# A change to a kernel

A Trainium2 kernel in Tile. Each change is traced through the code before it is run; then its result is given, and at the end why.

## The inputs

From the reference program:

~~~python
D_MODEL = 2048
BATCH = 1
SEQ = 512
DEPTH = 1
GRID_W = 64
MIX_DIM = D_MODEL
CONV_DIM = MIX_DIM // 2
NA_HEADS = 16
NA_HEAD_DIM = 64
NA_DIM = NA_HEADS * NA_HEAD_DIM
CONV_K = 31
WIN_H = 8
WIN_W = 16
IN_COLS = 2 * CONV_DIM + 3 * NA_DIM
D_FF = 5632
FFN_K = 3
EPS = 1e-6
kernel_name = "hybrid_conformer_conv_natten_convffn"
_drawn_inputs = setup_inputs
def setup_inputs(seed: int = 0) -> dict:
    key = jax.random.key(seed)
    ks = jax.random.split(key, 18)
    L = DEPTH
    def nrm(k, shape, scale):
        return jax.random.normal(k, shape, jnp.float32) * scale
    return {
        "x": nrm(ks[0], (BATCH, SEQ, D_MODEL), 1.0),
        "attn_norm_g": 1.0 + nrm(ks[1], (L, D_MODEL), 0.02),
        "w_in": nrm(ks[2], (L, D_MODEL, IN_COLS), D_MODEL ** -0.5),
        "conv_dw_w": nrm(ks[3], (L, CONV_K, CONV_DIM), CONV_K ** -0.5),
        "conv_dw_b": nrm(ks[4], (L, CONV_DIM), 0.02),
        "conv_ln_g": 1.0 + nrm(ks[5], (L, CONV_DIM), 0.02),
        "conv_ln_b": nrm(ks[6], (L, CONV_DIM), 0.02),
        "rpb": nrm(ks[7], (L, NA_HEADS, 2 * WIN_H - 1, 2 * WIN_W - 1), 0.1),
        "conv_out_g": 1.0 + nrm(ks[8], (L, CONV_DIM), 0.02),
        "na_out_g": 1.0 + nrm(ks[9], (L, NA_DIM), 0.02),
        "w_out": nrm(ks[10], (L, MIX_DIM, D_MODEL), MIX_DIM ** -0.5),
        "ffn_norm_g": 1.0 + nrm(ks[11], (L, D_MODEL), 0.02),
        "w_up": nrm(ks[12], (L, D_MODEL, 2 * D_FF), D_MODEL ** -0.5),
        "ffn_dw_w": nrm(ks[13], (L, FFN_K, 2 * D_FF), FFN_K ** -0.5),
        "ffn_dw_b": nrm(ks[14], (L, 2 * D_FF), 0.02),
        "w_down": nrm(ks[15], (L, D_FF, D_MODEL), D_FF ** -0.5),
        "final_norm_g": 1.0 + nrm(ks[16], (D_MODEL,), 0.02),
    }
def setup_inputs(seed=0):
    import zlib
    import numpy as np
    out = dict(_drawn_inputs(seed))
    spreads = {}
    factors = {'conv_dw_b': 2.711,
     'conv_ln_g': 4.234,
     'conv_ln_b': 4.912,
     'conv_out_g': 5.575,
     'na_out_g': 5.259,
     'ffn_norm_g': 5.03,
     'ffn_dw_b': 5.051,
     'final_norm_g': 2.902}
    for name, (base, spread) in spreads.items():
        noise = np.random.default_rng([zlib.crc32(name.encode()), seed]).standard_normal(out[name].shape)
        drawn = base * np.exp(spread * noise) if base else spread * noise
        out[name] = __import__('jax').numpy.asarray(drawn.astype(out[name].dtype))
    for name, factor in factors.items():
        out[name] = (out[name] * factor).astype(out[name].dtype)
    return out
~~~

## The kernel

This version passes the check below.

~~~python
from contextlib import ExitStack, contextmanager
import numpy as np
import concourse.bass as bass
import concourse.tile as tile
from concourse import mybir
from concourse.masks import make_identity
from concourse._compat import with_exitstack
F32 = mybir.dt.float32
F32R = mybir.dt.float32r
AF = mybir.ActivationFunctionType
ALU = mybir.AluOpType
AX = mybir.AxisListType
P = 128
D = 2048
S = 512
GW = 64
CONV = 1024
HEADS = 16
DH = 64
NA = 1024
CK = 31
WH = 8
WW = 16
FF = 5632
EPS = 1e-6
KD = D // P
NC_ = CONV // P
NP_ = HEADS // 2
NF = FF // P
U = 8
PAD = CK // 2
KW = 32
BLK = 16
NB = GW // BLK
KC0 = [0, 8, 24, 32]
H = S // 2
CH = 4
NCH = NF // CH
NT = 79
NR = 9
NEG = -1.0e30
ORDER = "aaaqqaqaaaqqaqqq"
NORM_AT = 5
PCOLS = [("g1", KD), ("dww", NC_ * CK), ("dwb", NC_), ("lng", NC_), ("lnb", NC_), ("cog", NC_),
         ("nag", NC_), ("g2", KD), ("fww", 2 * NF * 3), ("fwb", 2 * NF), ("g3", KD)]
POFF = {}
_o = 0
for _n, _w in PCOLS:
    POFF[_n] = _o
    _o += _w
NPAR = _o
@with_exitstack
def layer(ctx: ExitStack, tc: tile.TileContext, xT, w_in, w_out, w_up, w_down, par, tab, out):
    nc = tc.nc
    consts = ctx.enter_context(tc.tile_pool(name="consts", bufs=1))
    wpool = ctx.enter_context(tc.tile_pool(name="w", bufs=3))
    tp = ctx.enter_context(tc.tile_pool(name="t", bufs=NT))
    sm = ctx.enter_context(tc.tile_pool(name="sm", bufs=2))
    dram = ctx.enter_context(tc.tile_pool(name="dram", bufs=1, space=bass.MemoryType.DRAM))
    psm = ctx.enter_context(tc.tile_pool(name="psm", bufs=3, space=bass.MemoryType.PSUM))
    psa = ctx.enter_context(tc.tile_pool(name="psa", bufs=1, space=bass.MemoryType.PSUM))
    @contextmanager
    def shifted(by):
        at = tc.cur_priority
        tc.cur_priority = max(at + by, 0)
        yield
        tc.cur_priority = at + (tc.cur_priority - max(at + by, 0))
    def t2(name, dt=F32):
        return tp.tile([P, S], dt, tag="t2k", name=name)
    def t4(shape, name):
        return wpool.tile(shape, F32, tag="raw", name=name, bufs=NR)
    prm = consts.tile([P, NPAR], F32, name="prm")
    nc.sync.dma_start(prm, par)
    def pc(name, i):
        o = POFF[name] + i
        return prm[:, o:o + 1]
    ones = consts.tile([P, P], F32, name="ones")
    nc.vector.memset(ones, 1.0)
    ident = consts.tile([P, P], F32, name="ident")
    make_identity(nc, ident)
    def raw_unit(src, n):
        raw = t4([P, U * P], "raw")
        return raw, nc.sync.dma_start(raw[:, :n], src)
    def parts(raw, n):
        hi = wpool.tile([P, U * P], F32R, tag="whi", name="whi")
        lo = wpool.tile([P, U * P], F32R, tag="wlo", name="wlo")
        i = nc.scalar.activation(hi[:, :n], raw[:, :n], AF.Copy)
        j = nc.vector.tensor_sub(lo[:, :n], raw[:, :n], hi[:, :n].bitcast(F32))
        return hi, lo, i, j
    def unit(src, n):
        return parts(raw_unit(src, n)[0], n)[:2]
    def mm3(ps, w, wk, mh, ml, start, stop):
        hi, lo = w[:2]
        a = slice(wk * P, (wk + 1) * P)
        nc.tensor.matmul(ps, hi[:, a], mh, start=start, stop=False)
        nc.tensor.matmul(ps, hi[:, a], ml, start=False, stop=False)
        return nc.tensor.matmul(ps, lo[:, a], mh, start=False, stop=stop)
    steps = []
    def tick(behind):
        while steps:
            try:
                with tc.issue_after(behind.ins):
                    next(steps[0])
                return
            except StopIteration:
                steps.pop(0)
    def split(src, g, name):
        h, l = t2(name + "h", F32R), t2(name + "l", F32R)
        nc.scalar.activation(h, src, AF.Copy, scale=g)
        nc.vector.scalar_tensor_tensor(l, src, g, h.bitcast(F32), op0=ALU.mult, op1=ALU.subtract)
        return h, l
    def sum_sq(acc, src, first, to=slice(0, S)):
        if first:
            nc.scalar.activation(acc, src, AF.Square)
        else:
            q = t2("sq")[:, to]
            nc.scalar.activation(q, src, AF.Square)
            nc.vector.tensor_add(acc, acc, q)
    def rsqrt_steps(acc, n, name, to=slice(0, S), keep=True):
        m = (to.stop - to.start) // P
        ps = psa.tile([P, 2, S], F32, tag="sc", name="st")[:, 0]
        for i in range(m):
            nc.tensor.matmul(ps[:, i:i + 1], acc[:, to.start + i * P:to.start + (i + 1) * P], ones[:, 0:1],
                             start=True, stop=True)
        v, r, y = (sm.tile([P, S // P], F32, tag="rs" + c, name="rs" + c)[:, :m] for c in "vry")
        nc.vector.tensor_scalar(v, ps[:, :m], 1.0 / n, EPS, op0=ALU.mult, op1=ALU.add)
        nc.scalar.activation(r, v, AF.Sqrt)
        nc.vector.reciprocal(r, r)
        nc.vector.tensor_mul(y, v, r)
        nc.vector.tensor_mul(y, y, r)
        nc.vector.tensor_scalar(y, y, -0.5, 1.5, op0=ALU.mult, op1=ALU.add)
        nc.vector.tensor_mul(y, y, r)
        dg = t2("dg")
        for i in range(m):
            nc.vector.tensor_scalar(dg[:, i * P:(i + 1) * P], ident, y[:, i:i + 1], None, op0=ALU.mult)
        yield
        ps = psa.tile([P, 2, S], F32, tag="sc", name="st")[:, 0]
        nc.tensor.matmul(ps[:, :m * P], ones, dg[:, :m * P], start=True, stop=True)
        if not keep:
            return ps[:, :m * P]
        res = t2(name)
        nc.scalar.activation(res[:, to], ps[:, :m * P], AF.Copy)
        return res
    def rsqrt_of(*a, **k):
        g = rsqrt_steps(*a, **k)
        while True:
            try:
                next(g)
            except StopIteration as e:
                return e.value
    xs, x1, early = [], [], []
    acc1 = t2("acc1")
    pin = tc.keep_in_program_order
    first = [w_in[n, :, u * U * P:(u + 1) * U * P] for u in range(KD // U) for n in (NC_, 0)]
    for k in range(KD):
        x1.append(t2("x"))
        last = pin(nc.sync.dma_start(x1[k], xT[k]))
        h, l = t2("xh", F32R), t2("xl", F32R)
        pin(nc.scalar.activation(h, x1[k], AF.Copy, scale=pc("g1", k)))
        pin(nc.vector.scalar_tensor_tensor(l, x1[k], pc("g1", k), h.bitcast(F32), op0=ALU.mult, op1=ALU.subtract))
        xs.append((h, l))
        if k in (0, 2, 6, 15):
            raw, i = raw_unit(first[len(early)], U * P)
            pin(i)
            w = parts(raw, U * P)
            pin(w[2])
            pin(w[3])
            early.append(w[:2])
    early = [early[0], early[2], early[1], early[3]]
    rstd, late = [], []
    def stats1():
        for k in range(KD):
            sum_sq(acc1, x1[k], k == 0)
        for _ in range(3):
            yield
        rstd.append((yield from rsqrt_steps(acc1, D, "rstd1")))
    steps.append(stats1())
    def project(n):
        ps = psm.tile([P, S], F32, tag="mm", name="pj")
        for u in range(KD // U):
            w = early.pop(0) if early else unit(w_in[n, :, u * U * P:(u + 1) * U * P], U * P)
            for k in range(U):
                kk = u * U + k
                m = mm3(ps, w, k, xs[kk][0], xs[kk][1], kk == 0, kk == KD - 1)
            tick(m)
            while late:
                late.pop()()
        return ps
    ys, ypair = [], []
    def glu(i):
        pg, pv = project(NC_ + i), project(i)
        late.append(lambda: gated(i, pg, pv))
    def gated(i, pg, pv):
        g = t2("gate")
        nc.vector.tensor_mul(g, pg, rstd[0])
        nc.scalar.activation(g, g, AF.Sigmoid)
        nc.vector.tensor_mul(g, g, rstd[0])
        h = t2("ch")
        nc.vector.tensor_mul(h, pv, g)
        with shifted(600):
            if i % 2 == 0:
                ypair.append(t4([P, 2, S], "y"))
            y = ypair[-1][:, i % 2]
            o = POFF["dww"] + i * CK
            nc.vector.tensor_scalar(y, h, prm[:, o + PAD:o + PAD + 1], pc("dwb", i), op0=ALU.mult, op1=ALU.add)
            for j in range(CK):
                if j != PAD:
                    a, b = max(PAD - j, 0), S + min(PAD - j, 0)
                    nc.vector.scalar_tensor_tensor(y[:, a:b], h[:, a + j - PAD:b + j - PAD], prm[:, o + j:o + j + 1],
                                                   y[:, a:b], op0=ALU.mult, op1=ALU.add)
            ys.append(y)
    def group_a():
        acc = t2("acc")
        nc.vector.tensor_add(acc, ys[0], ys[1])
        for i in range(2, NC_):
            nc.vector.tensor_add(acc, acc, ys[i])
        ps = psa.tile([P, 2, S], F32, tag="sc", name="st")[:, 0]
        nc.tensor.matmul(ps, ones, acc, start=True, stop=True)
        mu = t2("mu")
        nc.vector.tensor_scalar(mu, ps, 1.0 / CONV, None, op0=ALU.mult)
        acc = t2("acc")
        for i in range(NC_):
            nc.vector.tensor_sub(ys[i], ys[i], mu)
            sum_sq(acc, ys[i], i == 0)
        r = rsqrt_of(acc, CONV, "rln")
        acc = t2("acc")
        for i in range(NC_):
            nc.vector.tensor_mul(ys[i], ys[i], r)
            nc.scalar.activation(ys[i], ys[i], AF.Silu, scale=pc("lng", i), bias=pc("lnb", i))
            sum_sq(acc, ys[i], i == 0)
        r = rsqrt_of(acc, CONV, "ra")
        for i in range(NC_):
            nc.vector.tensor_mul(ys[i], ys[i], r)
    aos = []
    acc_na = t2("accna")
    def grid(t, c0, w):
        return t.rearrange("p (r c) -> p r c", c=GW)[:, :, c0:c0 + w]
    def qkv(p):
        got = []
        for j, nm in enumerate("qkv"):
            ps = project(2 * NC_ + j * NP_ + p)
            if nm == "q":
                t = t2(nm)
                by = "p (r b c) -> p r b c"
                nc.vector.tensor_mul(t.rearrange("p (b r c) -> p r b c", b=NB, r=WH),
                                     ps.rearrange(by, b=NB, r=WH), rstd[0].rearrange(by, b=NB, r=WH))
            elif nm == "k":
                t = t2(nm)
                nc.vector.tensor_mul(t, ps, rstd[0])
            else:
                t = [t2("vw").rearrange("p (b k) -> p b k", b=2) for _ in range(NB // 2)]
                for b in range(NB):
                    nc.vector.tensor_mul(t[b // 2][:, b % 2].rearrange("p (r c) -> p r c", c=KW), grid(ps, KC0[b], KW),
                                         grid(rstd[0], KC0[b], KW))
            got.append(t)
        return got
    def attend(p, q, k, v):
        hps = [slice(j * DH, (j + 1) * DH) for j in range(2)]
        vt = []
        for half in range(2):
            ps = psa.tile([P, 4, P], F32, tag="tr", name="trv", bufs=2)
            for c in range(4):
                nc.tensor.transpose(ps[:, c, :], v[half][:, c // 2, c % 2 * P:(c % 2 + 1) * P], ident)
            t = t2("vt").rearrange("p (c k) -> p c k", c=4)
            nc.scalar.activation(t, ps, AF.Copy)
            vt.append(t)
        po = psa.tile([P, S], F32, tag="po", name="po")
        soft = []
        def scores(b0):
            both = psa.tile([P, 2, 2, 2 * P], F32, tag="sc", name="sc")
            for i in range(2):
                b = b0 + i
                for j, hp in enumerate(hps):
                    m = nc.tensor.matmul(both[:, j, i, :], q[hp, b * P:(b + 1) * P], grid(k, KC0[b], KW)[hp],
                                         start=True, stop=True)
                    if i or j:
                        pin(m)
            for j in range(2):
                tb = t2("tab").rearrange("p (i k) -> p i k", i=2)
                i = nc.sync.dma_start(tb, tab[2 * p + j][:, b0 // 2:b0 // 2 + 2])
                if p == 0:
                    pin(i)
                s = t2("s").rearrange("p (i k) -> p i k", i=2)
                nc.vector.scalar_tensor_tensor(s, both[:, j], DH ** -0.5, tb, op0=ALU.mult, op1=ALU.add)
                nm = sm.tile([P, 2], F32, tag="nm", name="nm")
                nc.vector.tensor_reduce(nm, s, axis=AX.X, op=ALU.max, negate=True)
                su = sm.tile([P, 2], F32, tag="su", name="su")
                for i in range(2):
                    nc.scalar.activation(s[:, i], s[:, i], AF.Exp, bias=nm[:, i:i + 1], accum_out=su[:, i:i + 1])
                nc.vector.reciprocal(su, su)
                for i in range(2):
                    nc.scalar.activation(s[:, i], s[:, i], AF.Copy, scale=su[:, i:i + 1])
                soft.append(s)
        pts = []
        def turn():
            pts.clear()
            for j in range(2):
                s = soft.pop(0)
                ps = psa.tile([P, 4, P], F32, tag="tr", name="trp", bufs=2)
                for i in range(2):
                    for ch in range(2):
                        m = nc.tensor.transpose(ps[:, 2 * i + ch, :], s[:, i, ch * P:(ch + 1) * P], ident)
                        if i or j or ch:
                            pin(m)
                pt = t2("pt").rearrange("p (c k) -> p c k", c=4)
                nc.scalar.activation(pt, ps, AF.Copy)
                pts.append(pt)
        def values(b0):
            for i in range(2):
                b = b0 + i
                for ch in range(2):
                    for j in (1, 0):
                        hp = hps[j]
                        m = nc.tensor.matmul(grid(po, b * BLK, BLK)[hp], vt[b // 2][:, 2 * (b % 2) + ch, hp],
                                             pts[j][:, 2 * i + ch, :], start=(ch == 0), stop=(ch == 1))
                        if (i, ch, j) != (0, 0, 1):
                            pin(m)
        yield
        scores(0)
        yield
        yield
        scores(2)
        turn()
        yield
        values(0)
        yield
        turn()
        yield
        values(2)
        ao = t2("ao")
        nc.scalar.activation(ao, po, AF.Copy)
        aos.append(ao)
        sum_sq(acc_na, ao, p == 0)
        yield
    p, n = -1, 0
    for step in ORDER:
        if step == "a":
            if n < 2:
                with tc.issue_after(last.ins):
                    glu(n)
            else:
                glu(n)
            n += 1
            continue
        p += 1
        steps.append(attend(p, *qkv(p)))
        if p == NORM_AT:
            with shifted(50):
                group_a()
    x2 = []
    for d in range(KD):
        xk = t2("x2")
        nc.sync.dma_start(xk, xT[d])
        x2.append(xk)
    def out_half(half, m, after=None):
        for d in range(KD):
            w = unit(w_out[half, d], U * P)
            ps = psm.tile([P, S], F32, tag="mm", name="po2")
            for k in range(U):
                i = mm3(ps, w, k, m[k][0], m[k][1], k == 0, k == U - 1)
            nc.vector.tensor_add(x2[d], x2[d], ps)
            tick(i)
            if after:
                after(d)
    ma = [split(ys[i], pc("cog", i), "ma") for i in range(NC_)]
    mb = []
    def norm_b():
        r = yield from rsqrt_steps(acc_na, NA, "rna")
        for i in range(NP_):
            nc.vector.tensor_mul(aos[i], aos[i], r)
            mb.append(split(aos[i], pc("nag", i), "mb"))
    steps.append(norm_b())
    out_half(0, ma)
    assert not steps
    acc2 = t2("acc2")
    xd = [dram.tile([P, S], F32, name=f"x2d{d}") for d in range(KD)]
    comb = [[] for _ in range(7)]
    def halves(src, c):
        t = t2("xc", F32R)
        nc.scalar.activation(t[:, :H], src, AF.Copy)
        nc.vector.tensor_sub(t[:, H:], src, t[:, :H].bitcast(F32))
        comb[c].append((t[:, :H], t[:, H:]))
    def after(d):
        nc.sync.dma_start(xd[d], x2[d])
        sum_sq(acc2, x2[d], d == 0)
        if d % 2 == 0:
            return
        b = []
        for i in (d - 1, d):
            t = t2("b")
            nc.scalar.activation(t, x2[i], AF.Copy, scale=pc("g2", i))
            b += [t[:, :H], t[:, H:]]
        b11, b12, b21, b22 = b
        t = t2("t")
        t1, t2_ = t[:, :H], t[:, H:]
        nc.vector.tensor_sub(t1, b11, b12)
        nc.vector.scalar_tensor_tensor(t2_, b22, -1.0, t1, op0=ALU.mult, op1=ALU.subtract)
        t = t2("t")
        t3, t4_ = t[:, :H], t[:, H:]
        nc.vector.tensor_sub(t3, b22, b12)
        nc.vector.scalar_tensor_tensor(t4_, t2_, -1.0, b21, op0=ALU.mult, op1=ALU.subtract)
        for c, f in enumerate((b11, t1, t2_, b21, t3, b22, t4_)):
            halves(f, c)
    out_half(1, mb, after)
    rstd2 = []
    def stats2():
        rstd2.append((yield from rsqrt_steps(acc2, D, "rstd2")))
    steps.append(stats2())
    def up(f):
        a11, a21, a22, a12 = (raw_unit(w_up[f, q], U * P)[0] for q in range(4))
        def product(c, w):
            w = parts(w, U * P)
            ps = (psa.tile([P, S], F32, tag="po", name="pu") if c == 6 else
                  psm.tile([P, S], F32, tag="mm", name="pu"))[:, :H]
            for k in range(U):
                m = mm3(ps, w, k, *comb[c][k], k == 0, k == U - 1)
            tick(m)
            return ps
        add = nc.vector.tensor_add
        uu, vv = t2("u"), t2("v")
        u, t, u2 = uu[:, :H], uu[:, H:], vv[:, :H]
        g, v = t2("g"), t2("vl")
        nc.scalar.activation(u, product(0, a11), AF.Copy)
        s_ = t4([P, U * P], "ws")
        add(s_, a21, a22)
        nc.scalar.activation(t, product(1, s_), AF.Copy)
        add(s_, s_, a11)
        add(u2, u, product(2, s_))
        add(t, t, u2)
        add(g[:, :H], u, product(3, a12))
        add(a21, a21, a11)
        ps = product(4, a21)
        add(u2, u2, ps)
        add(v[:, H:], t, ps)
        add(s_, s_, a12)
        add(g[:, H:], t, product(5, s_))
        add(v[:, :H], u2, product(6, a22))
        return g, v
    def conv3(a, n):
        y = t2("uy")
        o = POFF["fww"] + 3 * n
        nc.scalar.activation(y, a, AF.Identity, scale=prm[:, o + 1:o + 2], bias=pc("fwb", n))
        nc.vector.scalar_tensor_tensor(y[:, 1:], a[:, :S - 1], prm[:, o:o + 1], y[:, 1:], op0=ALU.mult, op1=ALU.add)
        nc.vector.scalar_tensor_tensor(y[:, :S - 1], a[:, 1:], prm[:, o + 2:o + 3], y[:, :S - 1],
                                       op0=ALU.mult, op1=ALU.add)
        return y
    def hidden(f):
        g, v = up(f)
        nc.vector.tensor_mul(g, g, rstd2[0])
        nc.vector.scalar_tensor_tensor(v, v, -1.0, rstd2[0], op0=ALU.mult, op1=ALU.mult)
        g, v = conv3(g, f), conv3(v, NF + f)
        nc.scalar.activation(g, g, AF.Silu)
        nc.vector.tensor_mul(g, g, v)
        return g
    def in_two(g):
        h, l = t2("hh", F32R), t2("hl", F32R)
        nc.scalar.activation(h, g, AF.Copy)
        nc.vector.tensor_sub(l, g, h.bitcast(F32))
        return h, l
    def down(f0, hs, ds):
        n = len(hs)
        for d0 in range(ds.start, ds.stop, U // n):
            w = unit(w_down[:, (f0 * KD + d0 * n) * P:(f0 * KD + d0 * n + U) * P], U * P)
            for d in range(d0, d0 + U // n):
                ps = psa.tile([P, S], F32, tag="tr", name="pd", bufs=2)
                for k in range(n):
                    mm3(ps, w, (d - d0) * n + k, *hs[k], k == 0, k == n - 1)
                t = t2("pdc")
                nc.scalar.activation(t, ps, AF.Copy)
                nc.gpsimd.dma_start(xd[d], t, accum_op=ALU.add)
    pend = None
    for c in range(NCH):
        hs = []
        for i in range(CH):
            hs.append(hidden(c * CH + i))
            at = [0, 4, 8, 12, 16] if c < NCH - 1 else [0, 0, 4, 8, 16]
            if pend is not None:
                down(*pend, slice(at[i], at[i + 1]))
        pend = (c * CH, [in_two(h) for h in hs])
    f0, hs = pend
    n = CH
    x2 = []
    for d in range(KD):
        xk = t2("x2")
        nc.sync.dma_start(xk, xd[d])
        x2.append(xk)
    ws = []
    for d0 in range(0, KD, 2):
        raw, _ = raw_unit(w_down[:, (f0 * KD + d0 * n) * P:(f0 * KD + (d0 + 2) * n) * P], 2 * n * P)
        for i in range(2):
            h, l = t2("dh", F32R), t2("dl", F32R)
            o = slice(i * n * P, (i + 1) * n * P)
            nc.scalar.activation(h, raw[:, o], AF.Copy)
            nc.vector.tensor_sub(l, raw[:, o], h.bitcast(F32))
            ws.append((h, l))
    def finish(d, r, to):
        nc.vector.scalar_tensor_tensor(x2[d][:, to], x2[d][:, to], pc("g3", d), r, op0=ALU.mult, op1=ALU.mult)
        nc.sync.dma_start(out[d, :, to], x2[d][:, to])
    done = None
    for t0 in range(0, S, S // 2):
        to = slice(t0, t0 + S // 2)
        acc3 = t2("acc3")
        for d in range(KD):
            ps = psm.tile([P, S], F32, tag="mm", name="pd")[:, to]
            for k in range(n):
                mm3(ps, ws[d], k, hs[k][0][:, to], hs[k][1][:, to], k == 0, k == n - 1)
            nc.vector.tensor_add(x2[d][:, to], x2[d][:, to], ps)
            sum_sq(acc3[:, to], x2[d][:, to], d == 0, to=to)
            if done is not None:
                finish(d, *done)
        done = (rsqrt_of(acc3, D, "rstd3", to=to, keep=False), to)
    for d in range(KD):
        finish(d, *done)
def _cols(a):
    return np.asarray(a).reshape(-1, P).T
def _units(w):
    k, n = w.shape
    return w.reshape(k // P, P, n // P, P).transpose(2, 1, 0, 3).reshape(n // P, P, k)
def kernel(**inputs):
    import concourse.bacc as bacc
    from concourse.bass_utils import run_bass_kernel_spmd
    a = {n: np.asarray(v) for n, v in inputs.items()}
    xT = np.ascontiguousarray(a["x"][0].T).reshape(KD, P, S)
    w_in = np.ascontiguousarray(_units(a["w_in"][0]))
    wo = a["w_out"][0]
    w_out = np.stack([_units(wo[:CONV]), _units(wo[CONV:])])
    w_up = _units(a["w_up"][0])
    wd = a["w_down"][0]
    w_down = np.concatenate([_units(wd[f * P:(f + CH) * P]).transpose(1, 0, 2).reshape(P, -1)
                             for f in range(0, NF, CH)], axis=1)
    wu = w_up.reshape(2, NF, P, KD // 2, 2, P).transpose(1, 0, 4, 2, 3, 5).reshape(NF, 4, P, U * P)
    w_up = np.ascontiguousarray(wu[:, [0, 2, 3, 1]])
    par = np.concatenate([
        _cols(a["attn_norm_g"][0]),
        a["conv_dw_w"][0].T.reshape(NC_, P, CK).transpose(1, 0, 2).reshape(P, -1),
        _cols(a["conv_dw_b"][0]), _cols(a["conv_ln_g"][0]), _cols(a["conv_ln_b"][0]),
        _cols(a["conv_out_g"][0]), _cols(a["na_out_g"][0]), _cols(a["ffn_norm_g"][0]),
        a["ffn_dw_w"][0].T.reshape(2 * NF, P, 3).transpose(1, 0, 2).reshape(P, -1),
        _cols(a["ffn_dw_b"][0]), _cols(a["final_norm_g"])], axis=1)
    rpb = a["rpb"][0]
    qr, qc = np.divmod(np.arange(P), BLK)
    kr, kc = np.divmod(np.arange(2 * P), KW)
    tab = np.full((HEADS, 3, P, 2 * P), NEG, rpb.dtype)
    for kind, b in ((0, 0), (1, 1), (2, 3)):
        c = b * BLK + qc[:, None]
        k = KC0[b] + kc[None, :]
        start = np.clip(c - WW // 2, 0, GW - WW)
        q_, k_ = np.nonzero((k >= start) & (k < start + WW))
        tab[:, kind, q_, k_] = rpb[:, kr[k_] - qr[q_] + WH - 1, (k - c)[q_, k_] + WW - 1]
    tab = np.ascontiguousarray(tab.transpose(0, 2, 1, 3))
    arrays = {"xT": xT, "w_in": w_in, "w_out": w_out, "w_up": w_up, "w_down": w_down,
              "par": np.ascontiguousarray(par), "tab": tab}
    nc = bacc.Bacc("TRN2", target_bir_lowering=False, num_devices=1, dynamic_dma_scratch_size=1024)
    args = [nc.dram_tensor(f"in_{n}", v.shape, mybir.dt.from_np(v.dtype), kind="ExternalInput").ap()
            for n, v in arrays.items()]
    out = nc.dram_tensor("out_T", (KD, P, S), F32, kind="ExternalOutput").ap()
    with tile.TileContext(nc) as tc:
        layer(tc, *args, out)
    r = run_bass_kernel_spmd(nc, [{f"in_{n}": v for n, v in arrays.items()}], core_ids=[0])
    return np.asarray(r.results[0]["out_T"]).reshape(D, S).T[None]
~~~

## The check

Each version is built for the chip and then run in the instruction-level simulator with its race detector on. The run must end, and the outputs must be finite and agree with the reference within bounds. A version can fail by a data race, a semaphore race, a deadlock, NaN or inf, wrong values, a read of memory that it has not written, or a refusal by the build. The simulator fills memory that was never written with NaN and refuses most reads of bytes that still belong to an earlier tile. Tile gives a tile its slot at its first write; tiles of one tag take their slots in the order in which the code first writes them, while other ready work may be reordered; a deadlock over slots is found when the kernel is built.

## Change 1, to the kernel above

~~~diff
--- before.py
+++ after.py
@@ -38,9 +38,11 @@
 NCH = NF // CH
 NT = 79
 NR = 9
+AHEAD = 0
 NEG = -1.0e30
 ORDER = "aaaqqaqaaaqqaqqq"
-NORM_AT = 5
+NORM_AT = 6
+RA_AFTER = 5
 PCOLS = [("g1", KD), ("dww", NC_ * CK), ("dwb", NC_), ("lng", NC_), ("lnb", NC_), ("cog", NC_),
          ("nag", NC_), ("g2", KD), ("fww", 2 * NF * 3), ("fwb", 2 * NF), ("g3", KD)]
 POFF = {}
@@ -95,15 +97,24 @@
         nc.tensor.matmul(ps, hi[:, a], mh, start=start, stop=False)
         nc.tensor.matmul(ps, hi[:, a], ml, start=False, stop=False)
         return nc.tensor.matmul(ps, lo[:, a], mh, start=False, stop=stop)
-    steps = []
+    steps, asteps = [], []
     def tick(behind):
-        while steps:
-            try:
-                with tc.issue_after(behind.ins):
-                    next(steps[0])
-                return
-            except StopIteration:
-                steps.pop(0)
+        for todo in (steps, asteps):
+            while todo:
+                try:
+                    with tc.issue_after(behind.ins):
+                        next(todo[0])
+                    break
+                except StopIteration:
+                    todo.pop(0)
+    plan, made = [], []
+    def weights():
+        at = weights.at
+        weights.at += 1
+        while len(made) < min(at + 1 + AHEAD, len(plan)):
+            made.append(plan[len(made)]())
+        return made[at]
+    weights.at = 0
     def split(src, g, name):
         h, l = t2(name + "h", F32R), t2(name + "l", F32R)
         nc.scalar.activation(h, src, AF.Copy, scale=g)
@@ -166,7 +177,18 @@
             pin(w[2])
             pin(w[3])
             early.append(w[:2])
-    early = [early[0], early[2], early[1], early[3]]
+    for i in (0, 2, 1, 3):
+        plan.append(lambda i=i: early[i])
+    a_, q_ = iter(range(NC_)), iter(range(NP_))
+    for step in ORDER:
+        i = next(a_ if step == "a" else q_)
+        for n in ((NC_ + i, i) if step == "a" else (2 * NC_ + j * NP_ + i for j in range(3))):
+            for u in range(KD // U):
+                plan.append(lambda n=n, u=u: unit(w_in[n, :, u * U * P:(u + 1) * U * P], U * P))
+    del plan[4:8]
+    for half in range(2):
+        for d in range(KD):
+            plan.append(lambda half=half, d=d: unit(w_out[half, d], U * P))
     rstd, late = [], []
     def stats1():
         for k in range(KD):
@@ -178,7 +200,7 @@
     def project(n):
         ps = psm.tile([P, S], F32, tag="mm", name="pj")
         for u in range(KD // U):
-            w = early.pop(0) if early else unit(w_in[n, :, u * U * P:(u + 1) * U * P], U * P)
+            w = weights()
             for k in range(U):
                 kk = u * U + k
                 m = mm3(ps, w, k, xs[kk][0], xs[kk][1], kk == 0, kk == KD - 1)
@@ -209,11 +231,13 @@
                     nc.vector.scalar_tensor_tensor(y[:, a:b], h[:, a + j - PAD:b + j - PAD], prm[:, o + j:o + j + 1],
                                                    y[:, a:b], op0=ALU.mult, op1=ALU.add)
             ys.append(y)
+    ma, ra = [], []
     def group_a():
         acc = t2("acc")
         nc.vector.tensor_add(acc, ys[0], ys[1])
         for i in range(2, NC_):
             nc.vector.tensor_add(acc, acc, ys[i])
+        yield
         ps = psa.tile([P, 2, S], F32, tag="sc", name="st")[:, 0]
         nc.tensor.matmul(ps, ones, acc, start=True, stop=True)
         mu = t2("mu")
@@ -222,15 +246,19 @@
         for i in range(NC_):
             nc.vector.tensor_sub(ys[i], ys[i], mu)
             sum_sq(acc, ys[i], i == 0)
-        r = rsqrt_of(acc, CONV, "rln")
+        yield
+        yield
+        r = yield from rsqrt_steps(acc, CONV, "rln")
         acc = t2("acc")
         for i in range(NC_):
             nc.vector.tensor_mul(ys[i], ys[i], r)
             nc.scalar.activation(ys[i], ys[i], AF.Silu, scale=pc("lng", i), bias=pc("lnb", i))
+            ma.append(split(ys[i], pc("cog", i), "ma"))
+        for i in range(NC_):
             sum_sq(acc, ys[i], i == 0)
-        r = rsqrt_of(acc, CONV, "ra")
-        for i in range(NC_):
-            nc.vector.tensor_mul(ys[i], ys[i], r)
+        for _ in range(RA_AFTER):
+            yield
+        ra.append((yield from rsqrt_steps(acc, CONV, "ra")))
     aos = []
     acc_na = t2("accna")
     def grid(t, c0, w):
@@ -345,33 +373,37 @@
         p += 1
         steps.append(attend(p, *qkv(p)))
         if p == NORM_AT:
-            with shifted(50):
-                group_a()
+            asteps.append(group_a())
     x2 = []
     for d in range(KD):
         xk = t2("x2")
         nc.sync.dma_start(xk, xT[d])
         x2.append(xk)
-    def out_half(half, m, after=None):
+    def out_half(m, read):
         for d in range(KD):
-            w = unit(w_out[half, d], U * P)
+            w = weights()
             ps = psm.tile([P, S], F32, tag="mm", name="po2")
             for k in range(U):
                 i = mm3(ps, w, k, m[k][0], m[k][1], k == 0, k == U - 1)
-            nc.vector.tensor_add(x2[d], x2[d], ps)
             tick(i)
-            if after:
-                after(d)
-    ma = [split(ys[i], pc("cog", i), "ma") for i in range(NC_)]
-    mb = []
+            read(d, ps)
+    mb, wait = [], []
     def norm_b():
         r = yield from rsqrt_steps(acc_na, NA, "rna")
         for i in range(NP_):
             nc.vector.tensor_mul(aos[i], aos[i], r)
             mb.append(split(aos[i], pc("nag", i), "mb"))
+    def read_a(d, ps):
+        wait.append((d, ps))
+        while ra and wait:
+            d, ps = wait.pop(0)
+            t = t2("oa")
+            nc.vector.tensor_mul(t, ps, ra[0])
+            nc.vector.tensor_add(x2[d], x2[d], t)
     steps.append(norm_b())
-    out_half(0, ma)
-    assert not steps
+    assert len(ma) == NC_
+    out_half(ma, read_a)
+    assert not steps and not asteps and not wait
     acc2 = t2("acc2")
     xd = [dram.tile([P, S], F32, name=f"x2d{d}") for d in range(KD)]
     comb = [[] for _ in range(7)]
@@ -380,7 +412,8 @@
         nc.scalar.activation(t[:, :H], src, AF.Copy)
         nc.vector.tensor_sub(t[:, H:], src, t[:, :H].bitcast(F32))
         comb[c].append((t[:, :H], t[:, H:]))
-    def after(d):
+    def after(d, ps):
+        nc.vector.tensor_add(x2[d], x2[d], ps)
         nc.sync.dma_start(xd[d], x2[d])
         sum_sq(acc2, x2[d], d == 0)
         if d % 2 == 0:
@@ -401,40 +434,60 @@
         nc.vector.scalar_tensor_tensor(t4_, t2_, -1.0, b21, op0=ALU.mult, op1=ALU.subtract)
         for c, f in enumerate((b11, t1, t2_, b21, t3, b22, t4_)):
             halves(f, c)
-    out_half(1, mb, after)
     rstd2 = []
     def stats2():
         rstd2.append((yield from rsqrt_steps(acc2, D, "rstd2")))
+    def factors(f):
+        def make(c):
+            if c == 0:
+                a[:] = [raw_unit(w_up[f, q], U * P)[0] for q in range(4)] + [t4([P, U * P], "ws")]
+            a11, a21, a22, a12, s_ = a
+            if c == 1:
+                add(s_, a21, a22)
+            elif c == 2:
+                add(s_, s_, a11)
+            elif c == 4:
+                add(a21, a21, a11)
+            elif c == 5:
+                add(s_, s_, a12)
+            return parts((a11, s_, s_, a12, a21, s_, a22)[c], U * P)[:2]
+        a = []
+        return [lambda c=c: make(c) for c in range(7)]
+    add = nc.vector.tensor_add
+    def down_units(c, i):
+        at = [0, 4, 8, 12, 16] if c < NCH - 1 else [0, 0, 4, 8, 16]
+        return range(at[i], at[i + 1], U // CH) if c else ()
+    def down_weights(f0, d0):
+        return w_down[:, (f0 * KD + d0 * CH) * P:(f0 * KD + d0 * CH + U) * P]
+    for c in range(NCH):
+        for i in range(CH):
+            plan.extend(factors(c * CH + i))
+            for d0 in down_units(c, i):
+                plan.append(lambda c=c, d0=d0: unit(down_weights((c - 1) * CH, d0), U * P))
+    out_half(mb, after)
     steps.append(stats2())
     def up(f):
-        a11, a21, a22, a12 = (raw_unit(w_up[f, q], U * P)[0] for q in range(4))
-        def product(c, w):
-            w = parts(w, U * P)
+        def product(c):
+            w = weights()
             ps = (psa.tile([P, S], F32, tag="po", name="pu") if c == 6 else
                   psm.tile([P, S], F32, tag="mm", name="pu"))[:, :H]
             for k in range(U):
                 m = mm3(ps, w, k, *comb[c][k], k == 0, k == U - 1)
             tick(m)
             return ps
-        add = nc.vector.tensor_add
         uu, vv = t2("u"), t2("v")
         u, t, u2 = uu[:, :H], uu[:, H:], vv[:, :H]
         g, v = t2("g"), t2("vl")
-        nc.scalar.activation(u, product(0, a11), AF.Copy)
-        s_ = t4([P, U * P], "ws")
-        add(s_, a21, a22)
-        nc.scalar.activation(t, product(1, s_), AF.Copy)
-        add(s_, s_, a11)
-        add(u2, u, product(2, s_))
+        nc.scalar.activation(u, product(0), AF.Copy)
+        nc.scalar.activation(t, product(1), AF.Copy)
+        add(u2, u, product(2))
         add(t, t, u2)
-        add(g[:, :H], u, product(3, a12))
-        add(a21, a21, a11)
-        ps = product(4, a21)
+        add(g[:, :H], u, product(3))
+        ps = product(4)
         add(u2, u2, ps)
         add(v[:, H:], t, ps)
-        add(s_, s_, a12)
-        add(g[:, H:], t, product(5, s_))
-        add(v[:, :H], u2, product(6, a22))
+        add(g[:, H:], t, product(5))
+        add(v[:, :H], u2, product(6))
         return g, v
     def conv3(a, n):
         y = t2("uy")
@@ -457,14 +510,13 @@
         nc.scalar.activation(h, g, AF.Copy)
         nc.vector.tensor_sub(l, g, h.bitcast(F32))
         return h, l
-    def down(f0, hs, ds):
-        n = len(hs)
-        for d0 in range(ds.start, ds.stop, U // n):
-            w = unit(w_down[:, (f0 * KD + d0 * n) * P:(f0 * KD + d0 * n + U) * P], U * P)
-            for d in range(d0, d0 + U // n):
+    def down(hs, ds):
+        for d0 in ds:
+            w = weights()
+            for d in range(d0, d0 + U // CH):
                 ps = psa.tile([P, S], F32, tag="tr", name="pd", bufs=2)
-                for k in range(n):
-                    mm3(ps, w, (d - d0) * n + k, *hs[k], k == 0, k == n - 1)
+                for k in range(CH):
+                    mm3(ps, w, (d - d0) * CH + k, *hs[k], k == 0, k == CH - 1)
                 t = t2("pdc")
                 nc.scalar.activation(t, ps, AF.Copy)
                 nc.gpsimd.dma_start(xd[d], t, accum_op=ALU.add)
@@ -473,11 +525,11 @@
         hs = []
         for i in range(CH):
             hs.append(hidden(c * CH + i))
-            at = [0, 4, 8, 12, 16] if c < NCH - 1 else [0, 0, 4, 8, 16]
-            if pend is not None:
-                down(*pend, slice(at[i], at[i + 1]))
-        pend = (c * CH, [in_two(h) for h in hs])
-    f0, hs = pend
+            if c == NCH - 1 and i == CH - 1:
+                hs = [in_two(h) for h in hs]
+            down(pend, down_units(c, i))
+        pend = hs if c == NCH - 1 else [in_two(h) for h in hs]
+    hs = pend
     n = CH
     x2 = []
     for d in range(KD):
@@ -486,7 +538,7 @@
         x2.append(xk)
     ws = []
     for d0 in range(0, KD, 2):
-        raw, _ = raw_unit(w_down[:, (f0 * KD + d0 * n) * P:(f0 * KD + (d0 + 2) * n) * P], 2 * n * P)
+        raw, _ = raw_unit(down_weights(NF - CH, d0), U * P)
         for i in range(2):
             h, l = t2("dh", F32R), t2("dl", F32R)
             o = slice(i * n * P, (i + 1) * n * P)
~~~

### Trace

1. Hunks, in order.
 - Constants: `AHEAD = 0`, `NORM_AT` 5 to 6, `RA_AFTER = 5`.
 - `tick` serves two lists, `steps` and `asteps`, one `next` each per call.
 - `weights()` takes units from `plan` into `made` (tags `raw`, `whi`, `wlo`, `ws`).
 - `plan` is filled for `w_in` and `w_out`; `project` calls `weights()`.
 - `group_a` becomes a generator with yields; it builds `ma` (tag `t2k`) before the "ra" normalisation, and leaves the factor in `ra`.
 - `out_half(m, read)` moves the reading of `ps` (PSUM tag `mm`) into a callback; `read_a` delays it until `ra` exists (new tile "oa", tag `t2k`).
 - `after` now also adds `ps` into `x2[d]`.
 - `factors`, `down_units`, `down_weights` and the shortened `up` and `down` move weight building into the plan; the last chunk calls `in_two` earlier.

2. Plan order for `w_in`. `first` lists (u0, NC_), (u0, 0), (u1, NC_), (u1, 0), so `early` taken as 0, 2, 1, 3 gives NC_ u0, NC_ u1, 0 u0, 0 u1. The loop over `ORDER` makes 8·2·2 + 8·3·2 = 80 entries after those four. Its first four entries, plan indices 4 to 7, repeat the same units, and `del plan[4:8]` removes exactly them. That leaves 80 entries against 80 calls from `project` (16 for the glus' pg, 16 for pv, 48 for qkv). The glu pair `(NC_ + i, i)` and qkv triple `2 * NC_ + j * NP_ + i` match the order of calls. This closes.

3. Plan order for the rest. `w_out` has 32 entries, with half 0 then half 1, as the two `out_half` calls consume them. For each f, `factors` gives seven entries, consumed by `product(0)` to `product(6)`; the down units follow for the same (c, i), as `down(pend, down_units(c, i))` does. With `AHEAD = 0`, entry `at` is made only when asked for, so `min(at + 1, len(plan))` adds one. `a` is assigned before `make` is ever called, and `add` is bound before `plan.extend` runs. The recurrences agree with the removed ones: `s_` = a21+a22, then +a11, then +a12 at c == 5, and `a21 + a11` at c == 4. Values are unchanged here.

4. Is `ys` complete when `group_a` starts? `ORDER` has 'a' at positions 0, 1, 2, 5, 7, 8, 9, 12 and 'q' at 3, 4, 6, 10, 11, 13, 14, 15. p = 6 is position 14; the last glu is at 12 and its `late` entry runs inside the first project of position 13. So eight entries exist before `asteps.append(group_a())`, and the generator body only starts at a later tick.

5. Count the advances of `group_a`. After the append only `qkv(7)` remains: three projects with two ticks each, six ticks.
 - Tick 1: sums into `acc`, stops at the first yield.
 - Tick 2: mean, subtraction, squares, stops at the first of the two yields.
 - Tick 3: second of the two.
 - Tick 4: first part of `rsqrt_steps` "rln", its yield.
 - Tick 5: "rln" finished, Silu, `ma` filled with eight splits, squares, first of `RA_AFTER` yields.
 - Tick 6: second of the five.
 So `assert len(ma) == NC_` holds at build time.

6. Continue into `out_half(ma, read_a)`. Each d makes one `tick(i)` followed by `read(d, ps)`.
 - d = 0: third of five yields. d = 1: fourth. d = 2: fifth.
 - d = 3: the first part of `rsqrt_steps` "ra" is traced, stopping at its internal yield.
 - d = 4: the second part runs, and `ra.append` happens; the generator ends.
 Hence in `read_a`, `while ra and wait` does nothing for d = 0, 1, 2, 3. At d = 4 the first `nc.vector.tensor_mul(t, ps, ra[0])` for d = 0 is traced, followed by the four others.

7. Question: how many `mm` tiles must be live? The five accumulations for d = 0..4 are all written by matmuls traced before any reader. `psm` is `tc.tile_pool(name="psm", bufs=3, space=bass.MemoryType.PSUM)` and "po2" uses tag "mm" with no `bufs` of its own. Three slots therefore exist: d = 0, 1 and 2 fill them, once the earlier `pj` tiles are released. The tile for d = 3 takes its slot at its first write, which needs the tile of d = 0 released. That release waits for every accessor of that tile, including `tensor_mul(t, ps, ra[0])`.

8. Can `ra[0]` be produced without the d = 3 matmuls? Its first part was traced in the tick of d = 3, under `with tc.issue_after(behind.ins)`, with `behind` the final `mm3` matmul of d = 3. `rsqrt_steps` begins with `nc.tensor.matmul(ps[:, i:i + 1], acc..., ones[:, 0:1])` on that same engine, so each of these gets an edge to d = 3's last matmul. The second part's `nc.tensor.matmul(ps[:, :m * P], ones, dg...)` likewise stands behind d = 4's last matmul. Reordering of ready work cannot help, as these edges forbid it.
 The circle: d = 3's first matmul waits for d = 0's slot; that slot waits for the multiply by `ra[0]`; `ra[0]` waits for the "ra" matmuls; they wait for d = 3's last matmul. Nothing outside breaks it.

9. Could a spare bank or another slot relieve it? PSUM has eight banks: `mm` holds three, "sc" a [P, 2, 512] fp32 tile of two, "tr" two, "po" one. That is 8 in all, and slots belong to their tag. The Trainium skill's page on PSUM gives 2 KiB per bank and eight per partition, so a [128, 512] fp32 tile is a whole bank and no sharing is possible.

10. Does anything stop tracing earlier? The `steps` list gets one advance per tick as earlier, and 16 ticks in `out_half` serve the remaining attends and `norm_b`, as the former loop did; `asteps` ends at d = 4 and `wait` empties there, so the assertion after it passes. `tensor_mul(t, ps, ra[0])` has a single PSUM operand, since `keep=True` copies the factor to SBUF through `res`; the PSUM page warns only of two.

11. Remaining places. Moving the "ra" factor after the product is legitimate: it is one value per token, the free axis of both `ma` and `ps`, so it commutes with the contraction. In the last chunk `hs` is split before `down(pend, ...)`, which still uses the former `pend`; for c = 0 `down_units` is empty. The final `raw_unit` uses U·P = 2·n·P columns, the same size.

12. Weighing: the arithmetic and plan order hold, but the delayed reads require four tiles in a tag of three before the factor that frees the first can be issued. The cycle exists on every schedule, so the slot allocation at build should stop with a deadlock before any value is computed.

Verdict before the run: it deadlocks (chance of passing: 4 in 100).

### Result

The version deadlocked.

~~~text
DeadlockException: Deadlock detected!
Tile po2_4208 (needed by I-4209, InstMatmult from kernel.py::97) is waiting for a slot of tag 'mm' of pool 'psm' (bufs=3); all of that tag's slots are held by po2_4073, po2_4118, po2_4162.
Tile whi_4411 (needed by I-4413, InstActivation from kernel.py::89) is waiting for a slot of tag 'whi' (without tag= or offset=, a tile's tag is its name) of pool 'w' (bufs=3); all of that tag's slots are held by whi_4204, whi_4284, whi_4334.
Tile raw_4814 (needed by I-4815, InstDMACopy from kernel.py::85) is waiting for a slot of tag 'raw' (without tag= or offset=, a tile's tag is its name) of pool 'w' (bufs=9); all of that tag's slots are held by raw_4409, raw_4451, raw_4499, raw_4546, raw_4600, raw_4678, raw_4712, raw_4746, raw_4780.
If the tiles on a line above must be live at the same time, raise bufs= for their tag or give some of them another tag.
  line 609, in kernel: with tile.TileContext(nc) as tc:
~~~

## Trying a fix

Step 8 found this circle. The message's po2_4208, needed by I-4209, is d = 3; po2_4073, po2_4118 and po2_4162 are d = 0, 1, 2. The whi and raw lines follow from it. `RA_AFTER = 5` sets it off: `ra` must finish in d = 2's tick.

~~~diff
--- before.py
+++ after.py
@@ -43,5 +43,5 @@
 ORDER = "aaaqqaqaaaqqaqqq"
 NORM_AT = 6
-RA_AFTER = 5
+RA_AFTER = 3
 PCOLS = [("g1", KD), ("dww", NC_ * CK), ("dwb", NC_), ("lng", NC_), ("lnb", NC_), ("cog", NC_),
          ("nag", NC_), ("g2", KD), ("fww", 2 * NF * 3), ("fwb", 2 * NF), ("g3", KD)]
~~~

With three yields, two fall in qkv(7)'s last two ticks and one at d = 0. The first part of "ra" is traced at d = 1 and the second at d = 2, so neither stands behind a matmul of d = 3, and three `mm` slots suffice. The "sc" slot is free of att 7 until d = 3. The remaining risk is a later fault that the deadlock hid; the `t2k` and `raw` counts there match the earlier kernel closely. Chance of passing: 90 in 100.

The patched version passed the check.

The pass confirms that with `RA_AFTER = 3` the factor is issued while three `mm` tiles wait; the patched version was not run on a chip. It cures the fault, giving up two ticks of delay before "ra". "`ra` must finish in d = 2's tick" is too narrow: that tick is the latest, and by the count `RA_AFTER = 2` would finish it at d = 1, which no run tested.

## Why change 1 failed

The deciding rule is Tile's release rule: a tile keeps its slot until every accessor of it has finished. Before the change, `group_a` had traced the whole "ra" normalisation before `out_half` began, and `nc.vector.tensor_add(x2[d], x2[d], ps)` stood ahead of `tick(i)`. No `ps` therefore waited for a factor traced behind a later d's matmuls.

On a chip. The build stops while the instructions are being ordered, so no program exists and nothing reaches a chip.

The trace in hindsight. Steps 5 to 8 decided it: the tick count, the three slots of `mm`, and the `issue_after` edges that place the "ra" matmuls behind later trips.

Step 12 is false in one count: "require four tiles in a tag of three before the factor that frees the first can be issued". The second half of "ra" stands behind the last matmul of d = 4, so five tiles are needed, as step 7's five accumulations say. The cycle already closes at the fourth.

Step 1 errs in listing `ws` as a tag: `t4` gives the tile named "ws" `tag="raw"`, so it shares the nine `raw` slots. This does not change the verdict.

The failing build computed no value, so it tested neither the plan order nor the arithmetic of steps 2, 3 and 11. The patched version keeps those lines and passes the check, values included.

To carry over. When a change delays the reading of accumulator tiles until a factor exists, count the generator's advances to the trip at which the factor is issued, and compare the unread tiles with the tag's `bufs`, including any `issue_after` edge that ties the factor to a later tile.
